# Two-layer trunk with windowed, mLSTM and forgetting attention and gated feed-forward

A Trainium2 kernel in Tile, and a series of changes to it. Each change is traced through the code, then its result is given.

The kernel runs two layers over 256 tokens of width 2048; in the products with the weights every FP32 operand is split into a high and a low F32R part, and three matmuls per product rebuild the precision. Weight chunks are loaded on the sync queue, split by ScalarE (`hi`) and VectorE (`lo`), and consumed by TensorE into PSUM banks of `pa` and `pm`. `pair_group` computes two column blocks together with a Strassen-like scheme on the mixed pairs and combines the products in a tile of tag `c`. In layer 1 each of four trips makes queries and keys for four heads, turns them (by DMA transpose with a deferred `join` in the first three trips, by `transpose_many` in the last), runs `attention`, and defers its value products to a closure `rest`, which fills `mh` and `ml` for `out_proj`. Dependencies between tiles, slot counts and the lists `later` and `todo` with `tc.issue_after` fix the order.

## The inputs

The reference program's inputs, by name, type and shape:

~~~text
x: float32 [1, 256, 2048]
norm_mix: float32 [2, 2048]
norm_ffn: float32 [2, 2048]
norm_final: float32 [2048]
w_in_even: float32 [1, 2048, 4616]
w_out_even: float32 [1, 2048, 2048]
swa_sinks: float32 [1, 16]
mlstm_b_i: float32 [1, 4]
mlstm_b_f: float32 [1, 4]
mlstm_head_gain: float32 [1, 1024]
w_in_odd: float32 [1, 2048, 6160]
fox_b_f: float32 [1, 16]
w_out_odd: float32 [1, 2048, 2048]
w_gate: float32 [2, 2048, 5632]
w_up: float32 [2, 2048, 5632]
w_down: float32 [2, 5632, 2048]
~~~

## The kernel

This version passes the check below. Parts that the changes do not touch are left out, as marked.

~~~python
from contextlib import ExitStack
import concourse.bass as bass
import concourse.tile as tile
from concourse import mybir
from concourse._compat import with_exitstack
F32 = mybir.dt.float32
BF16 = mybir.dt.bfloat16
F32R = mybir.dt.float32r
U16 = mybir.dt.uint16
AF = mybir.ActivationFunctionType
ALU = mybir.AluOpType
AX = mybir.AxisListType.X
PSUM = bass.MemoryType.PSUM
DRAM = bass.MemoryType.DRAM
P = 128
D = 2048
S = 256
NT = S // P
KT = D // P
FF = 5632
NB = 512
CK = 2
EPS = 1e-5
NEG = -1.0e30
SWA_H, HD, KVH = 16, 64, 4
ML_H, QK, VD = 4, 128, 256
FOX_H, FD = 16, 128
OFF_QS, OFF_KS = 0, 1024
OFF_QM, OFF_KM, OFF_VM, OFF_OM = 1536, 2048, 2560, 3584
CAP = 15.0
FILL = 24
ORDER = ((0, 0), (1, 1), (0, 2), (1, 3), (0, 4), (1, 5), (0, 6), (0, 7))
DOWN = {
# ... lines 34 to 36 left out
MID = 6
MID_DOWN = 5
AHEAD = (5, 6)
MIX = ((0, 0), (1, 1), (0, 2), (1, 3), (0, 4), (1, 5), (0, 6), (0, 7))
NX = 3
W_RAWS = 4
LATER = (6, 10, 3, 5)
LATER_DOWN = (5, 6)
RAWS = 4
PARTS = (0, 3, 7, 11)
def mixed_of(order):
    return [p for w, p in order if w]
@with_exitstack
def trunk(
# ... lines 51 to 69 left out
):
    nc = tc.nc
    sp_ = ctx.enter_context(tc.tile_pool(name="split", bufs=1))
    xh = sp_.tile([P, KT, S], F32R, name="xh")
    xl = sp_.tile([P, KT, S], F32R, name="xl")
    mh = sp_.tile([P, KT, S], F32R, name="mh")
    ml = sp_.tile([P, KT, S], F32R, name="ml")
    wp = ctx.enter_context(tc.tile_pool(name="wp", bufs=6))
    wr = ctx.enter_context(tc.tile_pool(name="wr", bufs=4))
    cp = ctx.enter_context(tc.tile_pool(name="cp", bufs=1))
    sm = ctx.enter_context(tc.tile_pool(name="sm", bufs=2))
    fill = ctx.enter_context(tc.tile_pool(name="fill", bufs=1)).tile([P, FILL], F32, name="fill")
    nc.gpsimd.memset(fill[:, 0:8], 0.0)
    pa = ctx.enter_context(tc.tile_pool(name="pa", bufs=4, space=PSUM))
    pm = ctx.enter_context(tc.tile_pool(name="pm", bufs=4, space=PSUM))
    dp = ctx.enter_context(tc.tile_pool(name="dp", bufs=1, space=DRAM))
    warm = cp.tile([P, 1], F32, name="warm")
# ... lines 87 to 89 left out
    gp = early.enter_context(tc.tile_pool(name="gp", bufs=1))
    gn = [gp.tile([2 * KT, P], F32, name=f"gn{i}") for i in range(2)]
    nc.scalar.dma_start(gn[0], norm_mix.rearrange("l (k p) -> (l k) p", p=P))
    def load_raw(w, k0, c0, n, pool=wr, bufs=4):
        raw = pool.tile([P, CK, NB], F32, tag="raw", name="raw", bufs=bufs)
        nc.sync.dma_start(
            raw[:, :, 0:n], w[k0 * P : (k0 + CK) * P, c0 : c0 + n].rearrange("(k p) n -> p k n", p=P)
        )
        return raw
    wi = w_in_even[0]
    h = cp.tile([P, NT, D], F32, name="h")
# ... lines 101 to 106 left out
    ident = cp.tile([P, P], F32, name="ident")
# ... lines 108 to 111 left out
    ones = cp.tile([P, P], F32, name="ones")
    nc.gpsimd.memset(ones, 1.0)
    upper = cp.tile([P, P], F32, name="upper")
# ... lines 115 to 117 left out
    mhalf = cp.tile([P, 8], F32, name="mhalf")
    nc.gpsimd.memset(mhalf, -0.5)
    nc.gpsimd.dma_start(gn[1], norm_ffn.rearrange("l (k p) -> (l k) p", p=P))
    bias_g = cp.tile([P, 8], F32, name="bias_g")
    nc.gpsimd.dma_start(bias_g[:, 0:4], mlstm_b_i[0].partition_broadcast(P))
    nc.gpsimd.dma_start(bias_g[:, 4:8], mlstm_b_f[0].partition_broadcast(P))
    sink = cp.tile([P, SWA_H], F32, name="sink")
    nc.gpsimd.dma_start(sink, swa_sinks[0].partition_broadcast(P))
    bias_f = cp.tile([P, FOX_H], F32, name="bias_f")
    nc.gpsimd.dma_start(bias_f, fox_b_f[0].partition_broadcast(P))
    gT = cp.tile([P, 4 * KT], F32, name="gT")
    def gain_columns(i):
        pg = pm.tile([P, NB], F32, tag="pm", name="pg")
        nc.tensor.transpose(pg[:, 0 : 2 * KT], gn[i], ident[0 : 2 * KT, 0 : 2 * KT])
        nc.vector.tensor_copy(gT[:, 2 * i * KT : 2 * (i + 1) * KT], pg[:, 0 : 2 * KT])
    gain_columns(0)
    latest = [None]
    def load_chunk(w, k0, c0, n):
        raw = ahead.pop(0) if ahead else load_raw(w, k0, c0, n)
        return split_chunk(raw, n)
    def split_chunk(raw, n):
        hi = wp.tile([P, CK, NB], F32R, tag="hi", name="hi")
        lo = wp.tile([P, CK, NB], F32R, tag="lo", name="lo")
        latest[0] = nc.scalar.copy(hi[:, :, 0:n], raw[:, :, 0:n])
        nc.vector.tensor_tensor(
            out=lo[:, :, 0:n], in0=raw[:, :, 0:n], in1=hi[:, :, 0:n].bitcast(F32), op=ALU.subtract
        )
        return hi, lo
    def new_acc():
        return [pa.tile([P, NB], F32, tag="acc", name="acc") for _ in range(NT)]
    later = []
    def run_due(todo, step):
        while todo and todo[0][0] <= step:
            with tc.issue_after(latest[0].ins):
                todo.pop(0)[1]()
    def gemm(acc, lhs, w, c0, n, k_from, k_to, k_all, skew=1, step=0):
        k0 = k_from
        while k0 < k_to:
# ... lines 156 to 170 left out
            k0 += len(chunks) * CK
    def x_of(k):
        return xh[:, k, :], xl[:, k, :]
    def m_of(k):
        return mh[:, k, :], ml[:, k, :]
    def project(w, c0, n):
        acc = new_acc()
        gemm(acc, x_of, w, c0, n, 0, KT, KT)
        return acc
    sums = {}
    def square_sum(key, n):
        if n == 0:
            sums[key] = sm.tile([P, NT, 4], F32, tag="ss", name="ss")
        for t in range(NT):
            junk = sm.tile([P, NB], BF16, tag="junk", name="junk", bufs=1)
            nc.scalar.activation(
                junk, h[:, t, n * NB : (n + 1) * NB], AF.Square, accum_out=sums[key][:, t, n : n + 1]
            )
    def rstd(key):
        tot = sm.tile([P, NT], F32, tag="tot", name="tot")
        nc.vector.reduce_sum(tot, sums[key], axis=AX)
        nc.vector.tensor_scalar(tot, tot, 1.0 / D, EPS, op0=ALU.mult, op1=ALU.add)
        r = sm.tile([P, NT], F32, tag="r", name="r")
        nc.gpsimd.tensor_tensor(out=r, in0=tot, in1=mhalf[:, 0:NT], op=ALU.pow)
        return r
    def whole(hi, lo, pair):
        ks = slice(2 * pair, 2 * pair + 2)
        return lambda full: nc.vector.tensor_tensor(
            out=full, in0=hi[:, ks, :].bitcast(F32), in1=lo[:, ks, :].bitcast(F32), op=ALU.add
        )
    def sums_of(pool, sh, sl, copies, full=None, tags=("tmp", "tmp")):
        if full is None:
            full = pool.tile([P, 2, NT, P], F32, tag=tags[0], name="full")
            copies(full.rearrange("p i t q -> p i (t q)"))
        s = pool.tile([P, 4, P], F32, tag=tags[1], name="s4")
        nc.vector.tensor_tensor(out=s[:, 0, :], in0=full[:, 0, 1, :], in1=full[:, 1, 1, :], op=ALU.add)
        nc.vector.tensor_tensor(out=s[:, 1, :], in0=s[:, 0, :], in1=full[:, 0, 0, :], op=ALU.subtract)
        nc.vector.tensor_tensor(out=s[:, 2, :], in0=full[:, 0, 0, :], in1=full[:, 0, 1, :], op=ALU.subtract)
        nc.vector.tensor_tensor(out=s[:, 3, :], in0=full[:, 1, 0, :], in1=s[:, 1, :], op=ALU.subtract)
        split_plain(sh, sl, s)
    def split_scaled(idx, n, extra=None, joined=None):
        for half in range(2):
            if joined is None:
                pt = pm.tile([P, 2, NT, P], F32, tag="pm", name="pt")
# ... lines 215 to 232 left out
                def copies(full):
                    for i in range(2):
                        g = gT[:, idx * KT + 2 * pair + i : idx * KT + 2 * pair + i + 1]
                        nc.scalar.mul(full[:, i, :], pt[:, i, :, :].rearrange("p t q -> p (t q)"), g)
                sums_of(pool, sh[:, j, :, :], sl[:, j, :, :], copies)
    def split_turned(idx, n, flat, turned, extra=None):
# ... lines 239 to 244 left out
        def join():
            ju = flat.bitcast(U16).rearrange("p (n b) -> p n b", b=2)
            for b in range(2):
                nc.scalar.copy(ju[:, :, b], turned[:, b, :, :, :].rearrange("p k t q -> p (k t q)"))
            split_scaled(idx, n, extra, flat.rearrange("p (k s) -> p k s", k=4))
        return join
    def scrap(fp, n):
        if n % 2 == 0:
            box = fp.tile([P, 4, NB], F32, tag="c", name="box", bufs=1)
            halves = box[:, 0:2, :], box[:, 2:4, :]
        elif n == 3:
            halves = [fp.tile([P, 3, NB], F32, tag=f"sd{i}", name="box", bufs=1)[:, 0:CK, :] for i in range(2)]
        else:
            halves = [fp.tile([P, CK, NB], F32, tag="raw", name="box", bufs=RAWS) for _ in range(2)]
        flat, turned = (a.rearrange("p a n -> p (a n)") for a in halves)
        return flat, turned.bitcast(U16).rearrange("p (b k t q) -> p b k t q", b=2, t=NT, q=P)
    def split_plain(dst_h, dst_l, src):
        nc.scalar.copy(dst_h, src)
        nc.vector.tensor_tensor(out=dst_l, in0=src, in1=dst_h.bitcast(F32), op=ALU.subtract)
    def add_out(acc, n):
        for t in range(NT):
            o = h[:, t, n * NB : (n + 1) * NB]
            nc.vector.tensor_tensor(out=o, in0=acc[t], in1=o, op=ALU.add)
    def transpose_many(dst, srcs):
        m = len(srcs)
        pt = pm.tile([P, 4, P], F32, tag="pm", name="ptm")
        for i, s_ in enumerate(srcs):
            nc.tensor.transpose(pt[:, i, :], s_, ident)
        nc.vector.tensor_copy(dst, pt[:, 0:m, :])
    def attention(sp, q_of, k_of, v_of, dv, scale, bias0, bias1, k_tile, sinks=None, negc=None, s_bufs=2):
        s = sp.tile([P, 4, 3 * P], F32, tag="s", name="s", bufs=s_bufs)
        for b, cols, bias in ((0, P, bias0), (1, S, bias1)):
            pq = [pm.tile([P, 2, cols], F32, tag="pm", name=f"p{b}") for _ in range(2)]
            for j in range(4):
                nc.tensor.matmul(pq[j % 2][:, j // 2, :], q_of(j, b), k_of(j)[:, 0:cols], start=True, stop=True)
            for half in range(2):
                hs = slice(half, 4, 2)
                nc.vector.scalar_tensor_tensor(
                    out=s[:, hs, b * P : b * P + cols],
                    in0=pq[half],
                    scalar=scale,
                    in1=bias[:, hs, :],
                    op0=ALU.mult,
                    op1=ALU.add,
                )
        parts = (slice(0, P), slice(P, 3 * P))
        mx = sm.tile([P, NT, 4], F32, tag="mx", name="mx")
        for b in range(NT):
            nc.vector.reduce_max(mx[:, b, :], s[:, :, parts[b]], axis=AX)
        neg = sm.tile([P, NT, 4], F32, tag="neg", name="neg")
        den = sm.tile([P, NT, 4], F32, tag="den", name="den")
        if sinks is not None:
            sk = sinks[:, None, :].broadcast_to([P, NT, 4])
            nc.vector.tensor_tensor(out=mx, in0=mx, in1=sk, op=ALU.max)
            nc.vector.tensor_scalar(neg, mx, -1.0, None, op0=ALU.mult)
        else:
            nc.vector.tensor_tensor(out=mx, in0=mx, in1=negc, op=ALU.subtract)
            nc.vector.scalar_tensor_tensor(
                out=neg, in0=negc, scalar=-1.0, in1=mx, op0=ALU.mult, op1=ALU.subtract
            )
        for b in range(NT):
# ... lines 306 to 310 left out
        if sinks is not None:
            es = sm.tile([P, NT, 4], F32, tag="es", name="es")
            nc.vector.tensor_tensor(out=es, in0=neg, in1=sk, op=ALU.add)
            nc.scalar.activation(es, es, AF.Exp)
            nc.vector.tensor_tensor(out=den, in0=den, in1=es, op=ALU.add)
        rec = sm.tile([P, NT, 4], F32, tag="rec", name="rec")
        nc.vector.reciprocal(rec, den)
# ... lines 318 to 321 left out
        def rest():
            t0 = sp.tile([P, 4, S], F32, tag="t0", name="t0", bufs=1)
            t1 = sp.tile([P, 4, P], F32, tag="t1", name="t1", bufs=1)
            for half in range(2):
                pt = pm.tile([P, 2, S], F32, tag="pm", name="pp")
                for jj in range(2):
                    j = 2 * half + jj
                    for b in range(NT):
                        nc.tensor.transpose(pt[:, jj, b * P : (b + 1) * P], s[:, j, b * P : (b + 1) * P], ident)
                nc.scalar.copy(t0[:, 2 * half : 2 * half + 2, :], pt)
            pt = pm.tile([P, 4, P], F32, tag="pm", name="pp1")
            for j in range(4):
                nc.tensor.transpose(pt[:, j, :], s[:, j, 2 * P : 3 * P], ident)
            nc.vector.tensor_copy(t1, pt)
            def pv(po, j):
                nc.tensor.matmul(po, v_of(j, 0), t0[:, j, :], start=True, stop=False)
                nc.tensor.matmul(po[:, P : 2 * P], v_of(j, 1), t1[:, j, :], start=False, stop=True)
            per = P // dv
            for q in range(0, 4 // per, 2):
                po = pm.tile([P, 2, S], F32, tag="pm", name="po")
                for i in range(2):
                    for u in range(per):
                        pv(po[u * dv : (u + 1) * dv, i, :], (q + i) * per + u)
                ks = slice(k_tile + q, k_tile + q + 2)
                split_plain(mh[:, ks, :], ml[:, ks, :], po)
        return rest
    def spare_halves():
        return [
            tuple(
                m[:, 8 + 4 * a : 12 + 4 * a, :].rearrange("p k s -> p (k s)").rearrange("p (c n) -> p c n", c=2)
                for m in (mh, ml)
            )
            for a in range(2)
        ]
    def out_proj(w, idx, key, extra):
        last, rest = KT - 4, []
        for n0 in (0, 2):
            accs = [new_acc() for _ in range(2)]
            for i in range(2):
                gemm(accs[i], m_of, w, (n0 + i) * NB, NB, 0, last, KT, step=6 * i)
            for i in range(2):
                gemm(accs[i], m_of, w, (n0 + i) * NB, NB, last, KT, KT, step=6)
                add_out(accs[i], n0 + i)
                (later if n0 == 0 else rest).append(
                    (LATER[n0 + i], split_turned(idx, n0 + i, *scrap(extra[2], n0 + i), extra))
                )
                square_sum(key, n0 + i)
        return rest
    def three(o, ah, al, hi, lo, start, stop):
        nc.tensor.matmul(o, ah, hi, start=start, stop=False)
        nc.tensor.matmul(o, ah, lo, start=False, stop=False)
        nc.tensor.matmul(o, al, hi, start=False, stop=stop)
    def bank(par, name):
        return pm.tile([P, NB], F32, tag="pm", name=name) if par else pa.tile([P, NB], F32, tag="acc", name=name)
    def pair_group(fp, par, lhs, sums, mats, order, todo=(), halves=None):
        plain = [[bank(par, "acc") for _ in range(NT)] for _ in range(2)]
        todo = list(todo)
        prods = None
        kinds = [kind for kind, _ in order]
        t0, t1 = slice(0, P), slice(P, 2 * P)
        for pos, (kind, pair) in enumerate(order):
            k0 = 2 * pair
            if not kind:
                last = pos == len(order) - 1
                walk = [(i, t) for i in range(CK) for t in range(NT)]
                if last:
                    walk.sort(key=lambda it: it[1])
                for m, (w, c0) in enumerate(mats):
                    hi, lo = load_chunk(w, k0, c0, NB)
                    run_due(todo, pos)
                    for i, t in walk:
                        ah, al = lhs(k0 + i)
                        ts = slice(t * P, (t + 1) * P)
                        three(
                            plain[m][t], ah[:, ts], al[:, ts], hi[:, i, :], lo[:, i, :],
                            pos == 0 and i == 0, last and i == CK - 1,
                        )
                continue
            first, last = 1 not in kinds[:pos], 1 not in kinds[pos + 1 :]
            if first:
                prods = [bank(1 - par, "prod") for _ in range(4)]
            ra, rb = (load_raw(w, k0, c0, NB, fp, W_RAWS if halves else RAWS) for w, c0 in mats)
            hg, lg = split_chunk(ra, NB)
            run_due(todo, pos)
            t4 = ra if halves else fp.tile([P, 2, NB], F32, tag="t4", name="t4", bufs=1)
            ta, tb, tc_, td = (
                (ra[:, 0, :], rb[:, 0, :], rb[:, 1, :], ra[:, 1, :])
                if halves
                else (t4[:, 0, :], t4[:, 1, :], ra[:, 0, :], ra[:, 1, :])
            )
            hu = wp.tile([P, CK, NB], F32R, tag="hi", name="hi")
            lu = wp.tile([P, CK, NB], F32R, tag="lo", name="lo")
# ... lines 414 to 419 left out
            for src in (ra, rb) if halves else (t4, ra):
                if halves:
                    hs, ls = halves.pop(0)
                    halves.append((hs, ls))
                else:
                    hs = fp.tile([P, 2, NB], F32R, tag="ht", name="ht")
                    ls = fp.tile([P, 2, NB], F32R, tag="lt", name="lt")
                split_plain(hs, ls, src)
                parts.append((hs, ls))
            where = ((0, 0), (1, 0), (1, 1), (0, 1)) if halves else ((0, 0), (0, 1), (1, 0), (1, 1))
            ht = [parts[a][0][:, b, :] for a, b in where]
            lt = [parts[a][1][:, b, :] for a, b in where]
            sh, sl = sums(pair)
            xa, la = lhs(k0)
            xb, lb = lhs(k0 + 1)
            three(prods[0], xa[:, t0], la[:, t0], hg[:, 0, :], lg[:, 0, :], first, last)
            three(plain[0][0], xb[:, t0], lb[:, t0], hg[:, 1, :], lg[:, 1, :], False, False)
            three(plain[1][0], sh[:, 3, :], sl[:, 3, :], hu[:, 1, :], lu[:, 1, :], False, False)
            three(prods[1], sh[:, 0, :], sl[:, 0, :], ht[0], lt[0], first, last)
            three(prods[2], sh[:, 2, :], sl[:, 2, :], ht[1], lt[1], first, last)
            three(prods[3], sh[:, 1, :], sl[:, 1, :], ht[2], lt[2], first, last)
            three(plain[0][1], xb[:, t1], lb[:, t1], ht[3], lt[3], False, False)
        c = fp.tile([P, 4, NB], F32, tag="c", name="c", bufs=1)
        nc.scalar.copy(c[:, 0, :], prods[0])
        nc.vector.tensor_tensor(out=c[:, 2, :], in0=prods[3], in1=c[:, 0, :], op=ALU.add)
        nc.vector.tensor_tensor(out=c[:, 1, :], in0=prods[2], in1=c[:, 2, :], op=ALU.add)
        nc.vector.tensor_tensor(out=c[:, 3, :], in0=prods[1], in1=c[:, 1, :], op=ALU.add)
        nc.vector.tensor_tensor(out=c[:, 2, :], in0=prods[1], in1=c[:, 2, :], op=ALU.add)
        return plain, c
    def ffn(layer, fp, sx, sd, key, todo, idx_next=None, key_next=None, finish=None):
        r = rstd(key)
        def sums_x(pair):
            j = mixed_of(ORDER).index(pair)
            return sx[0][:, j, :, :], sx[1][:, j, :, :]
        for g0, g1 in zip(PARTS, PARTS[1:]):
            end = g1 == PARTS[-1]
            nk = 4 * (g1 - g0)
            order = DOWN[nk // 2]
            for g in range(g0, g1):
                par = (g1 - 1 - g) % 2
                plain, c = pair_group(
                    fp, par, x_of, sums_x, [(w_gate[layer], g * NB), (w_up[layer], g * NB)], ORDER, todo
                )
                todo = []
                for m in range(2):
                    for t in range(NT):
                        o = c[:, 2 * m + t, :]
                        nc.vector.tensor_tensor(out=o, in0=plain[m][t], in1=o, op=ALU.add)
                for t in range(NT):
                    nc.scalar.activation(c[:, t, :], c[:, t, :], AF.Silu, scale=r[:, t : t + 1])
                for t in range(NT):
                    nc.vector.scalar_tensor_tensor(
                        out=c[:, t, :], in0=c[:, 2 + t, :], scalar=r[:, t : t + 1], in1=c[:, t, :], op0=ALU.mult, op1=ALU.mult
                    )
                if g == g1 - 1 and nk < 16:
                    for half in range(2):
                        pt = bank(par, "pf").rearrange("p (i q) -> p i q", i=2)
                        for i in range(2):
                            cs = (2 * half + i) * P
# ... lines 479 to 491 left out
                turned = [fp.tile([P, 4, NT, P], U16, tag="tmp", name="turned") for _ in range(2)]
                for b in range(2):
                    nc.scalar.copy(flat[:, b, :, :], cu[:, 0:2, :, b])
                    for t in range(NT):
                        nc.sync.dma_start_transpose(turned[b][:, :, t, :], flat[:, b, t, :])
                def join(c=c, turned=turned, g=g, g0=g0, order=order):
                    ct = c[:, 0:2, :].rearrange("p a n -> p (a n)")
                    cb = ct.bitcast(U16).rearrange("p (n b) -> p n b", b=2)
# ... lines 500 to 516 left out
                todo = [(MID if g < g1 - 1 else MID_DOWN, join)]
            def sums_d(pair, order=order):
                j = mixed_of(order).index(pair)
                return sd[0][:, j, :, :], sd[1][:, j, :, :]
            def close(acc, n):
                if not end:
                    add_out(acc, n)
                elif idx_next is None:
                    finish(acc, n, gf)
                else:
                    add_out(acc, n)
                    if n < 1:
                        todo.append((LATER_DOWN[n], split_turned(idx_next, n, *scrap(fp, n))))
                    else:
                        split_scaled(idx_next, n)
                    square_sum(key_next, n)
            gf = None
            wd = w_down[layer][4 * g0 * P : 4 * g1 * P, :]
            for n0 in (0, 2):
# ... lines 536 to 545 left out
                if end and idx_next is None:
                    gf = fp.tile([P, D], F32, tag="c", name="gf", bufs=1)
# ... lines 548 to 554 left out
    def close_layer(layer, w_out, idx, key, **rest):
        with tc.tile_pool(name=f"fp{layer}", bufs=2) as fp:
            nx = len(mixed_of(ORDER))
            nd = max(len(mixed_of(o)) for o in DOWN.values())
            sx = [fp.tile([P, nx, 4, P], F32R, name=f"sx{i}", bufs=1) for i in range(2)]
            todo = out_proj(w_out, idx, key, (*sx, fp))
            sd = [fp.tile([P, nd, 4, P], F32R, tag=f"sd{i}", name=f"sd{i}", bufs=1) for i in range(2)]
            ffn(layer, fp, sx, sd, key, todo, **rest)
# ... lines 563 to 571 left out
    with tc.tile_pool(name="ev", bufs=1) as ev:
        dist = ev.tile([P, S], F32, name="dist")
# ... lines 574 to 580 left out
        future = ev.tile([P, P], F32, name="future")
# ... lines 582 to 585 left out
        gain = ev.tile([P, ML_H * VD], F32, name="gain")
        nc.gpsimd.dma_start(gain, mlstm_head_gain[0].partition_broadcast(P))
        def natural(sp, acc, n, name, scale=r):
            t_ = sp.tile([P, NT, n], F32, tag=name, name=name)
            for t in range(NT):
                nc.scalar.mul(t_[:, t, :], acc[t][:, 0:n], scale[:, t : t + 1])
            return t_
        with tc.tile_pool(name="sw", bufs=1) as sw:
            nk = KVH * HD
            kd = sw.tile([P, NT, KVH, 2, HD], F32, name="kd")
            vs = sw.tile([P, NT, nk], F32, name="vs")
# ... lines 597 to 603 left out
            ks = sw.tile([P, KVH, S], F32, name="ks")
# ... lines 605 to 609 left out
            def swa(g, qn):
                qt = sw.tile([P, 2, S], F32, tag="qt", name="qt", bufs=2)
# ... lines 612 to 619 left out
                bias = sw.tile([P, 4, S], F32, tag="alibi", name="bias", bufs=2)
# ... lines 621 to 623 left out
                def half_of(j):
                    return slice((j % 2) * HD, (j % 2 + 1) * HD)
# ... lines 626 to 641 left out
        og = ev.tile([P, NT, ML_H * VD], F32, name="og")
        def gate_out(acc, c0, n):
            for t in range(NT):
                o = og[:, t, c0 : c0 + n]
                nc.scalar.activation(o, acc[t][:, 0:n], AF.Sigmoid, scale=r[:, t : t + 1])
                nc.gpsimd.tensor_tensor(out=o, in0=o, in1=gain[:, c0 : c0 + n], op=ALU.mult)
        acc = project(wi, OFF_OM + 768, 256 + 8)
        gates = ev.tile([P, NT, 8], F32, name="gates")
# ... lines 650 to 657 left out
        nlf = ev.tile([P, NT, 4], F32, name="nlf")
        nc.scalar.activation(nlf, gates[:, :, 4:8], AF.Exp, scale=-1.0)
        nc.scalar.activation(nlf, nlf, AF.Ln, bias=1.0)
        pu = pm.tile([P, NB], F32, tag="pm", name="pu")
# ... lines 662 to 666 left out
        ut = ev.tile([4, 2 * P + 1], F32, name="ut")
        nc.vector.tensor_copy(ut, pu[0:4, 0 : 2 * P + 1])
        mt = ev.tile([4, S], F32, name="mt")
        edge = ev.tile([4, 2], F32, name="edge")
# ... lines 671 to 678 left out
        pn = pm.tile([P, NB], F32, tag="pm", name="pn")
# ... lines 680 to 685 left out
        nat = ev.tile([P, 3, NT, 4], F32, name="nat")
        nc.vector.tensor_copy(nat.rearrange("p a c h -> p (a c h)"), pn[:, 0:24])
        un = ev.tile([P, NT, 4], F32, name="un")
        nc.vector.tensor_tensor(out=un, in0=ig, in1=nat[:, 0, :, :], op=ALU.add)
        ex = ev.tile([P, 4, 4], F32, name="ex")
# ... lines 691 to 694 left out
        sel = ev.tile([4, ML_H, P], F32, name="sel")
# ... lines 696 to 699 left out
        with tc.tile_pool(name="mp", bufs=1) as mp:
            dt_ = mp.tile([P, ML_H, NT, P], F32, name="dt_")
            for g in range(2):
                pb = pm.tile([P, 2, NT, P], F32, tag="pm", name="pb")
# ... lines 704 to 720 left out
            rq = sm.tile([P, NT], F32, tag="rq", name="rq")
            nc.vector.tensor_scalar(rq, r, QK**-0.5, None, op0=ALU.mult)
            qm = natural(mp, project(wi, OFF_QM, NB), NB, "qm", scale=rq)
            qsc = mp.tile([P, ML_H, QK], F32, name="qsc")
# ... lines 725 to 728 left out
            qmt = mp.tile([P, ML_H, S], F32, name="qmt")
            qst = mp.tile([P, ML_H, P], F32, name="qst")
# ... lines 731 to 737 left out
            kmt = mp.tile([P, ML_H, S], F32, name="kmt")
# ... lines 739 to 743 left out
            kw = mp.tile([P, ML_H, QK], F32, name="kw")
# ... lines 745 to 748 left out
            for c in range(NT):
                pq = pm.tile([P, ML_H, P], F32, tag="pm", name="pq")
# ... lines 751 to 754 left out
            ve = mp.tile([P, NT, ML_H, VD + 1], F32, name="ve")
            nc.gpsimd.memset(ve[:, :, :, VD : VD + 1], 1.0)
            ce = mp.tile([P, ML_H, VD + 1], F32, name="ce")
            def mlstm(hh):
                pc = pm.tile([P, NB], F32, tag="pm", name="pc")
                nc.tensor.matmul(pc[:, 0 : VD + 1], kw[:, hh, :], ve[:, 0, hh, :], start=True, stop=True)
                nc.vector.tensor_copy(ce[:, hh, :], pc[:, 0 : VD + 1])
                hv = mp.tile([P, NT, VD], F32, tag="hv", name="hv", bufs=2)
                st = sm.tile([P, 4, NT], F32, tag="st", name="st")
                for c in range(NT):
                    po = pm.tile([P, NB], F32, tag="pm", name="pom")
# ... lines 766 to 775 left out
                    junk = sm.tile([P, NB], BF16, tag="junk", name="junk", bufs=1)
# ... lines 777 to 788 left out
                pt = pm.tile([P, 2, S], F32, tag="pm", name="ptv")
# ... lines 790 to 804 left out
    close_layer(0, w_out_even[0], 2, "f0", idx_next=1, key_next="m1")
    r1 = rstd("m1")
    wi1 = w_in_odd[0]
    with tc.tile_pool(name="od", bufs=1) as od:
        sx = [od.tile([P, NX, 4, P], F32R, name=f"sx{i}") for i in range(2)]
        def nat1(acc, n, name, bufs=1):
            t_ = od.tile([P, NT, n], F32, tag=name, name=name, bufs=bufs)
            for t in range(NT):
                nc.scalar.mul(t_[:, t, :], acc[t][:, 0:n], r1[:, t : t + 1])
            return t_
        VT = 2 * FD
        c_v = 2 * FOX_H * FD
        acc = project(wi1, c_v + 14 * FD, VT + FOX_H)
        fg = od.tile([P, NT, FOX_H], F32, name="fg")
        for t in range(NT):
            nc.vector.scalar_tensor_tensor(
                out=fg[:, t, :],
                in0=acc[t][:, VT : VT + FOX_H],
                scalar=r1[:, t : t + 1],
                in1=bias_f,
                op0=ALU.mult,
                op1=ALU.add,
            )
        vtail = nat1(acc, VT, "vtail")
        v3 = nat1(project(wi1, c_v + 3 * NB, VT), VT, "v3")
        nl = od.tile([P, NT, FOX_H], F32, name="nl")
        nc.scalar.activation(nl, fg, AF.Abs)
        nc.scalar.activation(nl, nl, AF.Exp, scale=-1.0)
        nc.scalar.activation(nl, nl, AF.Ln, bias=1.0)
        nc.vector.scalar_tensor_tensor(out=nl, in0=fg, scalar=0.0, in1=nl, op0=ALU.min, op1=ALU.subtract)
        nc.vector.tensor_scalar(nl, nl, -1.0, None, op0=ALU.mult)
        pc = pm.tile([P, NB], F32, tag="pm", name="pcf")
        nc.tensor.matmul(pc[:, 0:FOX_H], upper, nl[:, 0, :], start=True, stop=True)
        nc.tensor.matmul(pc[:, FOX_H : 2 * FOX_H], ones, nl[:, 0, :], start=True, stop=False)
        nc.tensor.matmul(pc[:, FOX_H : 2 * FOX_H], upper, nl[:, 1, :], start=False, stop=True)
        negc = od.tile([P, NT, FOX_H], F32, name="negc")
        nc.vector.tensor_copy(negc.rearrange("p t h -> p (t h)"), pc[:, 0 : 2 * FOX_H])
        pr = pm.tile([P, NB], F32, tag="pm", name="prf")
        nc.tensor.matmul(pr[0:FOX_H, 0:P], nl[:, 0, :], upper, start=True, stop=True)
        nc.tensor.matmul(pr[0:FOX_H, P:S], nl[:, 0, :], ones, start=True, stop=False)
        nc.tensor.matmul(pr[0:FOX_H, P:S], nl[:, 1, :], upper, start=False, stop=True)
        negct = od.tile([FOX_H, S], F32, name="negct")
        nc.vector.tensor_copy(negct, pr[0:FOX_H, 0:S])
        scratch = dp.tile([FOX_H, S], F32, name="scratch")
        nc.gpsimd.dma_start(scratch, negct)
        def decay(i):
            heads = slice(4 * i, 4 * i + 4)
            cb1 = od.tile([P, 4, S], F32, tag="cb1", name="cb1")
            nc.gpsimd.dma_start(cb1, scratch[heads, :].partition_broadcast(P))
            cb0 = od.tile([P, 4, P], F32, tag="cb0", name="cb0")
            for dst, src in ((cb0, cb1[:, :, 0:P]), (cb1[:, :, P:S], cb1[:, :, P:S])):
                nc.gpsimd.affine_select(
                    out=dst, in_=src, pattern=[[0, 4], [-1, P]], compare_op=ALU.is_ge, fill=NEG, base=0, channel_multiplier=1
                )
            return cb0, cb1
        def turn(src, dst):
            planes = dst.rearrange("p k s -> p (k s)").bitcast(U16).rearrange("p (b t n) -> p b t n", b=2, t=NT)
            turned = src.rearrange("p t n -> p (t n)").bitcast(U16).rearrange("p (b k t q) -> p b k t q", b=2, t=NT, q=P)
            su = src.bitcast(U16).rearrange("p t (n b) -> p t n b", b=2)
            for b in range(2):
                nc.scalar.copy(planes[:, b, :, :], su[:, :, :, b])
            for b in range(2):
                for t in range(NT):
                    nc.sync.dma_start_transpose(turned[:, b, :, t, :], planes[:, b, t, :])
            def join():
                du = dst.rearrange("p k s -> p (k s)").bitcast(U16).rearrange("p (n b) -> p n b", b=2)
                for b in range(2):
                    nc.scalar.copy(du[:, :, b], turned[:, b, :, :, :].rearrange("p k t q -> p (k t q)"))
            return join
        for j, pair in enumerate(mixed_of(MIX)):
            sums_of(od, sx[0][:, j, :, :], sx[1][:, j, :, :], whole(xh, xl, pair), tags=("t0", "t1"))
        def sums_x(pair):
            j = mixed_of(MIX).index(pair)
            return sx[0][:, j, :, :], sx[1][:, j, :, :]
        halves = spare_halves()
        rest = None
        for i in range(4):
            qt = od.tile([P, 4, S], F32, tag="qt", name="qtf")
            kt = od.tile([P, 4, S], F32, tag="kt", name="ktf")
            plain, c = pair_group(
                od, 0, x_of, sums_x, [(wi1, i * NB), (wi1, FOX_H * FD + i * NB)], MIX, halves=halves
            )
            for m in range(2):
                for t in range(NT):
                    o = c[:, 2 * m + t, :]
                    nc.vector.tensor_tensor(out=o, in0=plain[m][t], in1=o, op=ALU.add)
                    nc.scalar.mul(o, o, r1[:, t : t + 1])
            for m, dst in enumerate((qt, kt)):
                if i < 3:
                    later.append((AHEAD[m], turn(c[:, 2 * m : 2 * m + 2, :], dst)))
                    continue
                for g in range(0, 4, 2):
                    transpose_many(
                        dst[:, g : g + 2, :].rearrange("p g (t q) -> p (g t) q", q=P),
                        [c[:, 2 * m + t, (g + u) * FD : (g + u + 1) * FD] for u in range(2) for t in range(NT)],
                    )
            if rest is not None:
                rest()
            cb0, cb1 = decay(i)
            vn = nat1(project(wi1, c_v + i * NB, NB), NB, "vn") if i < 3 else v3
            def v_of(j, b, i=i, vn=vn):
                if i == 3 and j >= 2:
                    return vtail[:, b, (j - 2) * FD : (j - 1) * FD]
                return vn[:, b, j * FD : (j + 1) * FD]
            rest = attention(
                od,
                lambda j, b, qt=qt: qt[:, j, b * P : (b + 1) * P],
                lambda j, kt=kt: kt[:, j, :],
                v_of,
                FD,
                FD**-0.5,
                cb0,
                cb1,
                4 * i,
                negc=negc[:, :, 4 * i : 4 * i + 4],
                s_bufs=1,
            )
        rest()
    ov = out[0].rearrange("(t p) d -> p t d", p=P)
    fs = cp.tile([P, NT, 4], F32, name="fs")
    ft = cp.tile([P, 3, NT], F32, name="ft")
    def finish(acc, n, gf):
        ns = slice(n * NB, (n + 1) * NB)
        for t in range(NT):
            o = h[:, t, ns]
            nc.vector.tensor_tensor(out=o, in0=acc[t], in1=o, op=ALU.add)
            junk = sm.tile([P, NB], BF16, tag="junk", name="junk", bufs=1)
            nc.scalar.activation(junk, o, AF.Square, accum_out=fs[:, t, n : n + 1])
# ... lines 933 to 935 left out
            if n == 2:
                nc.vector.reduce_sum(part, fs[:, t, 0:3], axis=AX)
                nc.vector.tensor_scalar(part, part, 1.0 / D, EPS, op0=ALU.mult, op1=ALU.add)
            if n < 3:
                continue
            nc.vector.tensor_scalar(mean, fs[:, t, 3:4], 1.0 / D, part, op0=ALU.mult, op1=ALU.add)
            nc.gpsimd.tensor_tensor(out=rs, in0=mean, in1=mhalf[:, 0:1], op=ALU.pow)
            nc.scalar.mul(h[:, t, 0 : 2 * NB], h[:, t, 0 : 2 * NB], rs)
            nc.vector.tensor_scalar(h[:, t, 2 * NB : 3 * NB], h[:, t, 2 * NB : 3 * NB], rs, None, op0=ALU.mult)
            nc.vector.scalar_tensor_tensor(out=o, in0=o, scalar=rs, in1=gf[:, ns], op0=ALU.mult, op1=ALU.mult)
# ... lines 946 to 949 left out
_INS = [
# ... lines 951 to 967 left out
_OUTS = [((1, S, D), "float32")]
def kernel(**inputs):
    import numpy as _np
    import concourse.bacc as _bacc
    import concourse.tile as _tile
    from concourse import mybir as _mybir
    from concourse.bass_utils import run_bass_kernel_spmd as _run
    nc = _bacc.Bacc("TRN2", target_bir_lowering=False, num_devices=1, dynamic_dma_scratch_size=2048)
    arrays, args = {}, []
    for name in _INS:
        a = _np.ascontiguousarray(inputs[name])
        arrays[f"in_{name}_dram"] = a
        args.append(
            nc.dram_tensor(f"in_{name}_dram", a.shape, _mybir.dt.from_np(a.dtype), kind="ExternalInput").ap()
        )
    for i, (shape, dtype) in enumerate(_OUTS):
        dt = _mybir.dt.from_np(_np.dtype(dtype))
        args.append(nc.dram_tensor(f"out_{i}_dram", shape, dt, kind="ExternalOutput").ap())
    with _tile.TileContext(nc, schedule_with_timeline_sim=True) as tc:
        trunk(tc, *args)
    r = _run(nc, [arrays], core_ids=[0])
    return r.results[0]["out_0_dram"]
~~~

## The check

Each version is built for the chip and then run in the instruction-level simulator with its race detector on. The run must end, and the outputs must be finite and agree with the reference within bounds. A version can fail by a data race (a PSUM bank conflict among them), a semaphore race, a deadlock, NaN or inf, wrong values, a read of memory that it has not written, or a refusal by the build. The simulator fills memory that was never written with NaN and refuses most reads of bytes that still belong to an earlier tile. Tile gives a tile its slot at its first write; tiles of one tag take their slots in the order in which the code first writes them, while other ready work may be reordered; a deadlock over slots is found when the kernel is built.

## Change 1, to the kernel above

This one passes the check and is taken as given; some later changes start from it.

~~~diff
--- before.py
+++ after.py
@@ -271,7 +271,7 @@
         for i, s_ in enumerate(srcs):
             nc.tensor.transpose(pt[:, i, :], s_, ident)
         nc.vector.tensor_copy(dst, pt[:, 0:m, :])
-    def attention(sp, q_of, k_of, v_of, dv, scale, bias0, bias1, k_tile, sinks=None, negc=None, s_bufs=2):
+    def attention(sp, q_of, k_of, v_of, dv, scale, bias0, bias1, k_tile, sinks=None, negc=None, s_bufs=2, causal=False):
         s = sp.tile([P, 4, 3 * P], F32, tag="s", name="s", bufs=s_bufs)
         for b, cols, bias in ((0, P, bias0), (1, S, bias1)):
             pq = [pm.tile([P, 2, cols], F32, tag="pm", name=f"p{b}") for _ in range(2)]
@@ -286,6 +286,11 @@
                     in1=bias[:, hs, :],
                     op0=ALU.mult,
                     op1=ALU.add,
+                )
+            if causal and b == 0:
+                o = s[:, :, 0:P]
+                nc.gpsimd.affine_select(
+                    out=o, in_=o, pattern=[[0, 4], [-1, P]], compare_op=ALU.is_ge, fill=NEG, base=0, channel_multiplier=1
                 )
         parts = (slice(0, P), slice(P, 3 * P))
         mx = sm.tile([P, NT, 4], F32, tag="mx", name="mx")
~~~

## Change 2, on top of change 1

~~~diff
--- before.py
+++ after.py
@@ -38,6 +38,7 @@
 MID_DOWN = 5
 AHEAD = (5, 6)
 MIX = ((0, 0), (1, 1), (0, 2), (1, 3), (0, 4), (1, 5), (0, 6), (0, 7))
+MIX0 = ((0, 0), (0, 1), (0, 2), (1, 3), (0, 4), (1, 5), (0, 6), (0, 7))
 NX = 3
 W_RAWS = 4
 LATER = (6, 10, 3, 5)
@@ -378,7 +379,7 @@
         nc.tensor.matmul(o, al, hi, start=False, stop=stop)
     def bank(par, name):
         return pm.tile([P, NB], F32, tag="pm", name=name) if par else pa.tile([P, NB], F32, tag="acc", name=name)
-    def pair_group(fp, par, lhs, sums, mats, order, todo=(), halves=None):
+    def pair_group(fp, par, lhs, sums, mats, order, todo=(), halves=None, inner=None):
         plain = [[bank(par, "acc") for _ in range(NT)] for _ in range(2)]
         todo = list(todo)
         prods = None
@@ -831,7 +832,6 @@
                 op1=ALU.add,
             )
         vtail = nat1(acc, VT, "vtail")
-        v3 = nat1(project(wi1, c_v + 3 * NB, VT), VT, "v3")
         nl = od.tile([P, NT, FOX_H], F32, name="nl")
         nc.scalar.activation(nl, fg, AF.Abs)
         nc.scalar.activation(nl, nl, AF.Exp, scale=-1.0)
@@ -856,8 +856,10 @@
             heads = slice(4 * i, 4 * i + 4)
             cb1 = od.tile([P, 4, S], F32, tag="cb1", name="cb1")
             nc.gpsimd.dma_start(cb1, scratch[heads, :].partition_broadcast(P))
-            cb0 = od.tile([P, 4, P], F32, tag="cb0", name="cb0")
-            for dst, src in ((cb0, cb1[:, :, 0:P]), (cb1[:, :, P:S], cb1[:, :, P:S])):
+            cb0 = cb1[:, :, 0:P]
+            if i == 3:
+                cb0 = od.tile([P, 4, P], F32, tag="c", name="cb0")
+            for dst, src in ((cb0, cb1[:, :, 0:P]), (cb1[:, :, P:S], cb1[:, :, P:S]))[i < 3 :]:
                 nc.gpsimd.affine_select(
                     out=dst, in_=src, pattern=[[0, 4], [-1, P]], compare_op=ALU.is_ge, fill=NEG, base=0, channel_multiplier=1
                 )
@@ -876,24 +878,27 @@
                 for b in range(2):
                     nc.scalar.copy(du[:, :, b], turned[:, b, :, :, :].rearrange("p k t q -> p (k t q)"))
             return join
-        for j, pair in enumerate(mixed_of(MIX)):
-            sums_of(od, sx[0][:, j, :, :], sx[1][:, j, :, :], whole(xh, xl, pair), tags=("t0", "t1"))
+        def sums_of_x(j, pair):
+            return lambda: sums_of(od, sx[0][:, j, :, :], sx[1][:, j, :, :], whole(xh, xl, pair), tags=("t0", "t1"))
+        todo = [(p, sums_of_x(j, pair)) for p, j, pair in [(1, 1, 3), (3, 2, 5), (6, 0, 1)]]
         def sums_x(pair):
             j = mixed_of(MIX).index(pair)
             return sx[0][:, j, :, :], sx[1][:, j, :, :]
         halves = spare_halves()
-        rest = None
-        for i in range(4):
-            qt = od.tile([P, 4, S], F32, tag="qt", name="qtf")
-            kt = od.tile([P, 4, S], F32, tag="kt", name="ktf")
-            plain, c = pair_group(
-                od, 0, x_of, sums_x, [(wi1, i * NB), (wi1, FOX_H * FD + i * NB)], MIX, halves=halves
-            )
+        def pair_nat(c0, c1, todo=(), order=MIX, inner=None):
+            plain, c = pair_group(od, 0, x_of, sums_x, [(wi1, c0), (wi1, c1)], order, todo, halves, inner)
             for m in range(2):
                 for t in range(NT):
                     o = c[:, 2 * m + t, :]
                     nc.vector.tensor_tensor(out=o, in0=plain[m][t], in1=o, op=ALU.add)
-                    nc.scalar.mul(o, o, r1[:, t : t + 1])
+            return c
+        rest, vs = None, []
+        for i in range(4):
+            qt = od.tile([P, 4, S], F32, tag="qt", name="qtf")
+            kt = od.tile([P, 4, S], F32, tag="kt", name="ktf")
+            c = pair_nat(i * NB, FOX_H * FD + i * NB, todo if i == 0 else (), MIX if i else MIX0, rest)
+            for a in range(2 * NT):
+                nc.scalar.mul(c[:, a, :], c[:, a, :], r1[:, a % NT : a % NT + 1])
             for m, dst in enumerate((qt, kt)):
                 if i < 3:
                     later.append((AHEAD[m], turn(c[:, 2 * m : 2 * m + 2, :], dst)))
@@ -903,11 +908,19 @@
                         dst[:, g : g + 2, :].rearrange("p g (t q) -> p (g t) q", q=P),
                         [c[:, 2 * m + t, (g + u) * FD : (g + u + 1) * FD] for u in range(2) for t in range(NT)],
                     )
-            if rest is not None:
-                rest()
             cb0, cb1 = decay(i)
-            vn = nat1(project(wi1, c_v + i * NB, NB), NB, "vn") if i < 3 else v3
-            def v_of(j, b, i=i, vn=vn):
+            if i == 0:
+                todo, later[:] = list(later), []
+                c = pair_nat(c_v, c_v + NB, todo)
+                for m in range(2):
+                    v = od.tile([P, NT, NB], F32, tag="vn", name="vn", bufs=2)
+                    for t in range(NT):
+                        nc.scalar.mul(v[:, t, :], c[:, 2 * m + t, :], r1[:, t : t + 1])
+                    vs.append(v)
+            elif i < 3:
+                n = NB if i == 1 else VT
+                vs.append(nat1(project(wi1, c_v + (i + 1) * NB, n), n, "vn", bufs=2))
+            def v_of(j, b, i=i, vn=vs[i]):
                 if i == 3 and j >= 2:
                     return vtail[:, b, (j - 2) * FD : (j - 1) * FD]
                 return vn[:, b, j * FD : (j + 1) * FD]
@@ -923,6 +936,7 @@
                 4 * i,
                 negc=negc[:, :, 4 * i : 4 * i + 4],
                 s_bufs=1,
+                causal=i < 3,
             )
         rest()
     ov = out[0].rearrange("(t p) d -> p t d", p=P)
@@ -977,7 +991,7 @@
     import concourse.tile as _tile
     from concourse import mybir as _mybir
     from concourse.bass_utils import run_bass_kernel_spmd as _run
-    nc = _bacc.Bacc("TRN2", target_bir_lowering=False, num_devices=1, dynamic_dma_scratch_size=2048)
+    nc = _bacc.Bacc("TRN2", target_bir_lowering=False, num_devices=1, dynamic_dma_scratch_size=4096)
     arrays, args = {}, []
     for name in _INS:
         a = _np.ascontiguousarray(inputs[name])
~~~

The change projects the first two value blocks through `pair_group`, moves early `sums_of` calls into `todo`, masks in `attention` for `i < 3`, and hands `rest` over as `inner`. Two things are to be checked: whether each `rest()` closure is run, so that all its tiles of `mh` and `ml` are written before `out_proj`, and whether `cb0` under tag `c` is written only after that slot's last read.

The diff's only edit inside `pair_group` is the signature, `halves=None, inner=None):`. The body is that of the version it starts from, which has no parameter `inner`, so none of its lines can call the closure. `pair_nat` forwards `rest` as `inner`: None at `i == 0`, then the closures of blocks 0, 1 and 2. The call under `if rest is not None:` is deleted, and `attention` rebinds `rest` each trip. The `rest()` after the loop runs block 3 only.

That closure has `k_tile` 12 and fills tiles 12 to 15 of `mh` and `ml`. Tiles 0 to 11 never receive this layer's heads; 8 to 11 hold the weight splits placed through `spare_halves`. All were written earlier, so no read is refused.

`cb0` takes tag `c` only at `i == 3`, where `transpose_many` reads `c` before `decay(i)` and no join follows; that place holds. But `out_proj` multiplies from `0` to `last`, which is tiles 0 to 11, so twelve of sixteen tiles contribute wrong numbers.

Verdict: it gives wrong values.

Result: the version gave wrong values.

~~~text
output 0 (1, 256, 2048): relative error 6.596e-01 (under 2e-2 is asked for); farthest at (0, 172, 1878): -14.17600154876709 for 14.233104705810547
~~~

## Change 3, to the kernel above

~~~diff
--- before.py
+++ after.py
@@ -271,7 +271,7 @@
         for i, s_ in enumerate(srcs):
             nc.tensor.transpose(pt[:, i, :], s_, ident)
         nc.vector.tensor_copy(dst, pt[:, 0:m, :])
-    def attention(sp, q_of, k_of, v_of, dv, scale, bias0, bias1, k_tile, sinks=None, negc=None, s_bufs=2):
+    def attention(sp, q_of, k_of, v_of, dv, scale, bias0, bias1, k_tile, sinks=None, negc=None, s_bufs=2, causal=False):
         s = sp.tile([P, 4, 3 * P], F32, tag="s", name="s", bufs=s_bufs)
         for b, cols, bias in ((0, P, bias0), (1, S, bias1)):
             pq = [pm.tile([P, 2, cols], F32, tag="pm", name=f"p{b}") for _ in range(2)]
@@ -286,6 +286,11 @@
                     in1=bias[:, hs, :],
                     op0=ALU.mult,
                     op1=ALU.add,
+                )
+            if causal:
+                o = s[:, :, 2 * b * P : (2 * b + 1) * P]
+                nc.gpsimd.affine_select(
+                    out=o, in_=o, pattern=[[0, 4], [-1, P]], compare_op=ALU.is_ge, fill=NEG, base=0, channel_multiplier=1
                 )
         parts = (slice(0, P), slice(P, 3 * P))
         mx = sm.tile([P, NT, 4], F32, tag="mx", name="mx")
@@ -851,12 +856,7 @@
             heads = slice(4 * i, 4 * i + 4)
             cb1 = od.tile([P, 4, S], F32, tag="cb1", name="cb1")
             nc.gpsimd.dma_start(cb1, scratch[heads, :].partition_broadcast(P))
-            cb0 = od.tile([P, 4, P], F32, tag="cb0", name="cb0")
-            for dst, src in ((cb0, cb1[:, :, 0:P]), (cb1[:, :, P:S], cb1[:, :, P:S])):
-                nc.gpsimd.affine_select(
-                    out=dst, in_=src, pattern=[[0, 4], [-1, P]], compare_op=ALU.is_ge, fill=NEG, base=0, channel_multiplier=1
-                )
-            return cb0, cb1
+            return cb1
         def turn(src, dst):
             planes = dst.rearrange("p k s -> p (k s)").bitcast(U16).rearrange("p (b t n) -> p b t n", b=2, t=NT)
             turned = src.rearrange("p t n -> p (t n)").bitcast(U16).rearrange("p (b k t q) -> p b k t q", b=2, t=NT, q=P)
@@ -877,18 +877,20 @@
             j = mixed_of(MIX).index(pair)
             return sx[0][:, j, :, :], sx[1][:, j, :, :]
         halves = spare_halves()
-        rest = None
-        for i in range(4):
-            qt = od.tile([P, 4, S], F32, tag="qt", name="qtf")
-            kt = od.tile([P, 4, S], F32, tag="kt", name="ktf")
-            plain, c = pair_group(
-                od, 0, x_of, sums_x, [(wi1, i * NB), (wi1, FOX_H * FD + i * NB)], MIX, halves=halves
-            )
+        def pair_nat(c0, c1, todo=()):
+            plain, c = pair_group(od, 0, x_of, sums_x, [(wi1, c0), (wi1, c1)], MIX, todo, halves)
             for m in range(2):
                 for t in range(NT):
                     o = c[:, 2 * m + t, :]
                     nc.vector.tensor_tensor(out=o, in0=plain[m][t], in1=o, op=ALU.add)
-                    nc.scalar.mul(o, o, r1[:, t : t + 1])
+            return c
+        rest, vs = None, []
+        for i in range(4):
+            qt = od.tile([P, 4, S], F32, tag="qt", name="qtf")
+            kt = od.tile([P, 4, S], F32, tag="kt", name="ktf")
+            c = pair_nat(i * NB, FOX_H * FD + i * NB)
+            for a in range(2 * NT):
+                nc.scalar.mul(c[:, a, :], c[:, a, :], r1[:, a % NT : a % NT + 1])
             for m, dst in enumerate((qt, kt)):
                 if i < 3:
                     later.append((AHEAD[m], turn(c[:, 2 * m : 2 * m + 2, :], dst)))
@@ -900,9 +902,20 @@
                     )
             if rest is not None:
                 rest()
-            cb0, cb1 = decay(i)
-            vn = nat1(project(wi1, c_v + i * NB, NB), NB, "vn") if i < 3 else v3
-            def v_of(j, b, i=i, vn=vn):
+            cb1 = decay(i)
+            if i == 0:
+                todo, later[:] = list(later), []
+                c = pair_nat(c_v, c_v + NB, todo)
+                for m in range(2):
+                    v = od.tile([P, NT, NB], F32, tag="vn", name="vn", bufs=2)
+                    for t in range(NT):
+                        nc.scalar.mul(v[:, t, :], c[:, 2 * m + t, :], r1[:, t : t + 1])
+                    vs.append(v)
+            elif i == 1:
+                vs.append(nat1(project(wi1, c_v + 2 * NB, NB), NB, "vn", bufs=2))
+            else:
+                vs.append(v3)
+            def v_of(j, b, i=i, vn=vs[i]):
                 if i == 3 and j >= 2:
                     return vtail[:, b, (j - 2) * FD : (j - 1) * FD]
                 return vn[:, b, j * FD : (j + 1) * FD]
@@ -913,11 +926,12 @@
                 v_of,
                 FD,
                 FD**-0.5,
-                cb0,
+                cb1[:, :, 0:P],
                 cb1,
                 4 * i,
                 negc=negc[:, :, 4 * i : 4 * i + 4],
                 s_bufs=1,
+                causal=True,
             )
         rest()
     ov = out[0].rearrange("(t p) d -> p t d", p=P)
~~~

The change moves causal masking from `decay` into `attention`, drops `cb0`, and computes the first two value blocks in one `pair_group` call with two `vn` slots. Two things are to be checked: whether the columns of `s` selected for each `b` are exactly that query tile's diagonal block, and whether the `od` pool fits in SBUF with a second `vn` slot and no `cb0`.

The slice is columns 0 to 127 for `b` 0 and 256 to 383 for `b` 1; `b` 1 fills 128 to 383 with key tile 0 first, so both are diagonal blocks. A second `vn` slot adds 4 KiB a partition and `cb0` returns 2 KiB; size is not what decides.

At `i == 2`, `later` receives two joins that read `turned`, a view of `c`, whose tag has one slot. `vs.append(v3)` calls no `project` and the `pair_nat` of `i == 3` has an empty `todo`, so the joins fall to `out_proj`, whose `gemm` calls carry `step`. Block 2's `attention` thus reads `qt` and `kt` as 16-bit planes too, but the build meets the slots first.

The `c` of `i == 3` waits for the joins. Its four `plain` banks fill `acc` until `c` is written, so `out_proj` gets no bank and its chunks keep all six `hi` slots. The join due at step 6 stands, by `tc.issue_after(latest[0].ins)`, behind the seventh `hi` copy, which has no slot.

Verdict: it deadlocks.

Result: the version deadlocked.

~~~text
DeadlockException: Deadlock detected!
Tile c_11369 (needed by I-11370, InstTensorCopy from kernel.py::448) is waiting for a slot of tag 'c' (without tag= or offset=, a tile's tag is its name) of pool 'od' (bufs=1); all of that tag's slots are held by c_10946.
Tile acc_11533 (needed by I-11543, InstMatmult from kernel.py::168) is waiting for a slot of tag 'acc' (without tag= or offset=, a tile's tag is its name) of pool 'pa' (bufs=4); all of that tag's slots are held by acc_11058, acc_11059, acc_11060, acc_11061.
Tile raw_11721 (needed by I-11722, InstDMACopy from kernel.py::95) is waiting for a slot of tag 'raw' (without tag= or offset=, a tile's tag is its name) of pool 'wr' (bufs=4); all of that tag's slots are held by raw_11647, raw_11667, raw_11685, raw_11703.
[cut]
~~~

## Change 4, on top of change 1

~~~diff
--- before.py
+++ after.py
@@ -38,6 +38,7 @@
 MID_DOWN = 5
 AHEAD = (5, 6)
 MIX = ((0, 0), (1, 1), (0, 2), (1, 3), (0, 4), (1, 5), (0, 6), (0, 7))
+MIX0 = ((0, 0), (0, 1), (0, 2), (1, 3), (0, 4), (1, 5), (0, 6), (0, 7))
 NX = 3
 W_RAWS = 4
 LATER = (6, 10, 3, 5)
@@ -856,12 +857,7 @@
             heads = slice(4 * i, 4 * i + 4)
             cb1 = od.tile([P, 4, S], F32, tag="cb1", name="cb1")
             nc.gpsimd.dma_start(cb1, scratch[heads, :].partition_broadcast(P))
-            cb0 = od.tile([P, 4, P], F32, tag="cb0", name="cb0")
-            for dst, src in ((cb0, cb1[:, :, 0:P]), (cb1[:, :, P:S], cb1[:, :, P:S])):
-                nc.gpsimd.affine_select(
-                    out=dst, in_=src, pattern=[[0, 4], [-1, P]], compare_op=ALU.is_ge, fill=NEG, base=0, channel_multiplier=1
-                )
-            return cb0, cb1
+            return cb1
         def turn(src, dst):
             planes = dst.rearrange("p k s -> p (k s)").bitcast(U16).rearrange("p (b t n) -> p b t n", b=2, t=NT)
             turned = src.rearrange("p t n -> p (t n)").bitcast(U16).rearrange("p (b k t q) -> p b k t q", b=2, t=NT, q=P)
@@ -882,18 +878,20 @@
             j = mixed_of(MIX).index(pair)
             return sx[0][:, j, :, :], sx[1][:, j, :, :]
         halves = spare_halves()
-        rest = None
-        for i in range(4):
-            qt = od.tile([P, 4, S], F32, tag="qt", name="qtf")
-            kt = od.tile([P, 4, S], F32, tag="kt", name="ktf")
-            plain, c = pair_group(
-                od, 0, x_of, sums_x, [(wi1, i * NB), (wi1, FOX_H * FD + i * NB)], MIX, halves=halves
-            )
+        def pair_nat(c0, c1, todo=()):
+            plain, c = pair_group(od, 0, x_of, sums_x, [(wi1, c0), (wi1, c1)], MIX, todo, halves)
             for m in range(2):
                 for t in range(NT):
                     o = c[:, 2 * m + t, :]
                     nc.vector.tensor_tensor(out=o, in0=plain[m][t], in1=o, op=ALU.add)
-                    nc.scalar.mul(o, o, r1[:, t : t + 1])
+            return c
+        rest, vs = None, []
+        for i in range(4):
+            qt = od.tile([P, 4, S], F32, tag="qt", name="qtf")
+            kt = od.tile([P, 4, S], F32, tag="kt", name="ktf")
+            c = pair_nat(i * NB, FOX_H * FD + i * NB)
+            for a in range(2 * NT):
+                nc.scalar.mul(c[:, a, :], c[:, a, :], r1[:, a % NT : a % NT + 1])
             for m, dst in enumerate((qt, kt)):
                 if i < 3:
                     later.append((AHEAD[m], turn(c[:, 2 * m : 2 * m + 2, :], dst)))
@@ -905,9 +903,20 @@
                     )
             if rest is not None:
                 rest()
-            cb0, cb1 = decay(i)
-            vn = nat1(project(wi1, c_v + i * NB, NB), NB, "vn") if i < 3 else v3
-            def v_of(j, b, i=i, vn=vn):
+            cb1 = decay(i)
+            if i == 0:
+                todo, later[:] = list(later), []
+                c = pair_nat(c_v, c_v + NB, todo)
+                for m in range(2):
+                    v = od.tile([P, NT, NB], F32, tag="vn", name="vn", bufs=2)
+                    for t in range(NT):
+                        nc.scalar.mul(v[:, t, :], c[:, 2 * m + t, :], r1[:, t : t + 1])
+                    vs.append(v)
+            elif i == 1:
+                vs.append(nat1(project(wi1, c_v + 2 * NB, NB), NB, "vn", bufs=2))
+            else:
+                vs.append(v3)
+            def v_of(j, b, i=i, vn=vs[i]):
                 if i == 3 and j >= 2:
                     return vtail[:, b, (j - 2) * FD : (j - 1) * FD]
                 return vn[:, b, j * FD : (j + 1) * FD]
@@ -918,11 +927,12 @@
                 v_of,
                 FD,
                 FD**-0.5,
-                cb0,
+                cb1[:, :, 0:P],
                 cb1,
                 4 * i,
                 negc=negc[:, :, 4 * i : 4 * i + 4],
                 s_bufs=1,
+                causal=True,
             )
         rest()
     ov = out[0].rearrange("(t p) d -> p t d", p=P)
~~~

The change removes `cb0` and the masking from `decay`, passes `causal=True` to `attention`, computes two value blocks in one `pair_group` call, and adds `MIX0`. Two things are to be checked: whether the diagonal blocks of `s` for both query tiles are masked before `reduce_max`, and whether the joins from `turn` read the first `c` before the second `pair_group` call writes its own.

In the version it starts from the mask block runs under `if causal and b == 0:` and fills columns 0 to 127 of `s`. Columns 256 to 383, query tile 1's diagonal block, were masked through `cb1` in `decay`, which the diff deletes, so that tile sees future keys. This fault spoils values only, and scheduling precedes any value.

At `i == 0` both joins enter `todo` with positions 5 and 6, and `run_due(todo, pos)` places them before the second call's `nc.scalar.copy(c[:, 0, :], prods[0])`; this order holds. At `i == 2`, `vs.append(v3)` stands where a `project` ran, and the `pair_nat` of `i == 3` has no `todo`, so two joins stay in `later` until the `gemm` calls of `out_proj`.

They read `turned`, a view of the only `c` slot, which the `c` of `i == 3` needs. That call's `plain` holds all four `acc` banks until its `c` exists, so `out_proj` starts no matmul and six chunks fill the `hi` slots. The seventh `hi` copy waits, and behind it, by `tc.issue_after(latest[0].ins)`, the join due at step 6.

Verdict: it deadlocks.

Result: the version deadlocked.

~~~text
DeadlockException: Deadlock detected!
Tile c_11360 (needed by I-11361, InstTensorCopy from kernel.py::449) is waiting for a slot of tag 'c' (without tag= or offset=, a tile's tag is its name) of pool 'od' (bufs=1); all of that tag's slots are held by c_10940.
Tile acc_11521 (needed by I-11531, InstMatmult from kernel.py::169) is waiting for a slot of tag 'acc' (without tag= or offset=, a tile's tag is its name) of pool 'pa' (bufs=4); all of that tag's slots are held by acc_11049, acc_11050, acc_11051, acc_11052.
Tile raw_11709 (needed by I-11710, InstDMACopy from kernel.py::96) is waiting for a slot of tag 'raw' (without tag= or offset=, a tile's tag is its name) of pool 'wr' (bufs=4); all of that tag's slots are held by raw_11635, raw_11655, raw_11673, raw_11691.
[cut]
~~~
